# A change to a kernel

A Trainium2 kernel in Tile. Each change is traced through the code before it is run; then its result is given, and at the end why.

## The inputs

From the reference program:

~~~python
D_MODEL = 1024
BATCH = 1
SEQ = 512
DEPTH = 1
GRID_W = 64
CTX_LEN = 256
D_MIX = D_MODEL
D_POOL = D_MIX // 2
POOL_WINDOWS = (2, 4, 8, 16)
POOL_GW = D_POOL // len(POOL_WINDOWS)
D_ATTN = D_MIX - D_POOL
NA_HEADS = 8
NA_HEAD_DIM = D_ATTN // NA_HEADS
NA_KH_MAX = 8
NA_KW = 16
D_IN = D_POOL + 3 * D_ATTN
PEER_HEADS = 8
PEER_NKEYS = 128
PEER_N_EXPERTS = PEER_NKEYS * PEER_NKEYS
PEER_TOPK = 16
PEER_DKEY = 256
PEER_TOKEN_BLOCK = 128
N_MOD = 6
EPS = 1e-6
kernel_name = 'hybrid_pool_natten_peer_dit_layer'
_drawn_inputs = setup_inputs
def setup_inputs(seed: int = 0) -> dict:
    key = jax.random.key(seed)
    ks = jax.random.split(key, 18)
    f32 = jnp.float32
    D = D_MODEL
    def nrm(k, shape, s):
        return jax.random.normal(k, shape, f32) * s
    return {
        'x': nrm(ks[0], (BATCH, SEQ, D), 1.0),
        'c': nrm(ks[1], (BATCH, D), 1.0),
        'ctx': nrm(ks[2], (BATCH, CTX_LEN, D), 1.0),
        'c_ctx': nrm(ks[3], (D,), 1.0),
        'ada_w': nrm(ks[4], (DEPTH, D, N_MOD * D), 0.5 * D ** -0.5),
        'ada_b': nrm(ks[5], (DEPTH, N_MOD * D), 0.01),
        'norm1_g': 1.0 + nrm(ks[6], (DEPTH, D), 0.05),
        'w_in': nrm(ks[7], (DEPTH, D, D_IN), D ** -0.5),
        'pool_w': nrm(ks[8], (DEPTH, len(POOL_WINDOWS), POOL_GW, POOL_GW), POOL_GW ** -0.5),
        'pool_scale': 1.0 + nrm(ks[9], (DEPTH, D_POOL), 0.1),
        'na_rpb': nrm(ks[10], (DEPTH, NA_HEADS, 2 * NA_KH_MAX - 1, 2 * NA_KW - 1), 0.2),
        'w_out': nrm(ks[11], (DEPTH, D_MIX, D), D_MIX ** -0.5),
        'norm2_g': 1.0 + nrm(ks[12], (DEPTH, D), 0.05),
        'peer_wq': nrm(ks[13], (DEPTH, D, PEER_HEADS * PEER_DKEY), D ** -0.5),
        'peer_keys': nrm(ks[14], (DEPTH, PEER_HEADS, 2, PEER_NKEYS, PEER_DKEY // 2), (PEER_DKEY // 2) ** -0.5),
        'peer_u': nrm(ks[15], (DEPTH, PEER_N_EXPERTS, D), D ** -0.5),
        'peer_v': nrm(ks[16], (DEPTH, PEER_N_EXPERTS, D), 0.5),
        'final_g': 1.0 + nrm(ks[17], (D,), 0.05),
    }
def setup_inputs(seed=0):
    import zlib
    import numpy as np
    out = dict(_drawn_inputs(seed))
    spreads = {}
    factors = {'ctx': 2.667, 'ada_b': 4.277, 'norm1_g': 4.156, 'na_rpb': 8.0, 'norm2_g': 2.827}
    for name, (base, spread) in spreads.items():
        noise = np.random.default_rng([zlib.crc32(name.encode()), seed]).standard_normal(out[name].shape)
        drawn = base * np.exp(spread * noise) if base else spread * noise
        out[name] = jnp.asarray(drawn.astype(out[name].dtype))
    for name, factor in factors.items():
        out[name] = (out[name] * factor).astype(out[name].dtype)
    return out
~~~

## The kernel

This version passes the check below. Parts that the changes do not touch are left out, as marked.

~~~python
from contextlib import ExitStack
import concourse.bass as bass
import concourse.tile as tile
from concourse import mybir
F32 = mybir.dt.float32
F32R = mybir.dt.float32r
BF = mybir.dt.bfloat16
F16 = mybir.dt.float16
I32 = mybir.dt.int32
U32 = mybir.dt.uint32
AF = mybir.ActivationFunctionType
OP = mybir.AluOpType
AX = mybir.AxisListType
P = 128
D = 1024
KC = D // P
SEQ = 512
CTX = 256
H = 8
NK = 128
TOPK = 16
EPS = 1e-6
NEG = -1e30
TD = 384
NAHEAD = 48
# ... lines 26 to 31 stand in the diff
NCAND = sum(SIZES)
WINDOWS = (2, 4, 8, 16)
def build(tc, A, out, taps=None):
    nc = tc.nc
    es = ExitStack()
    with es:
        _build(tc, nc, es, A, out, taps or {})
def _build(tc, nc, es, A, out, taps):
    PS = bass.MemoryType.PSUM
    persist = es.enter_context(tc.tile_pool(name="persist", bufs=1))
    stream = es.enter_context(tc.tile_pool(name="stream", bufs=1))
    dram = es.enter_context(tc.tile_pool(name="dram", bufs=1, space=bass.MemoryType.DRAM))
    ps1 = es.enter_context(tc.tile_pool(name="ps1", bufs=2, space=PS))
    def tap(name, ap):
        if name in taps:
            nc.sync.dma_start(taps[name], ap)
    act = nc.scalar.activation
    def mm3(o, lh, ll, rh, rl, start, stop):
        nc.tensor.matmul(o, lh, rh, start=start, stop=False)
        nc.tensor.matmul(o, lh, rl, start=False, stop=False)
        nc.tensor.matmul(o, ll, rh, start=False, stop=stop)
    def split(x, hi, lo):
        act(hi, x, AF.Copy)
        nc.vector.tensor_sub(lo, x, hi.bitcast(F32))
    dma_engines = [nc.sync]
    def load_raw(src, eng=None):
        t = stream.tile([P, KC, 256], F32, tag="raw", name="raw", bufs=3)
        (eng or nc.sync).dma_start(t, src)
        return t
    def load_split(src):
        t = load_raw(src)
        hi = stream.tile([P, KC, 256], F32R, tag="whi", name="whi", bufs=2)
        lo = stream.tile([P, KC, 256], F32R, tag="wlo", name="wlo", bufs=2)
        split(t, hi, lo)
        return hi, lo
    identf = persist.tile([P, P], F32, name="identf")
    nc.sync.dma_start(identf, A["ident"])
    small = persist.tile([P, 128], F32, name="small")
    nc.sync.dma_start(small, A["small"])
    g1T, g2T, psc, adab = small[:, 0:8], small[:, 8:16], small[:, 16:20], small[:, 20:68]
    edge = persist.tile([P, 64], F32, name="edge")
    nc.sync.dma_start(edge, A["edge"])
    mhalf = persist.tile([P, 8], F32, name="mhalf")
    nc.vector.memset(mhalf, -0.5)
    xq = [persist.tile([P, D], F32, name=f"xq{t}") for t in range(4)]
    modT = persist.tile([P, 48, 2], F32, name="modT")
    front = ExitStack()
    fp = front.enter_context(tc.tile_pool(name="front", bufs=1))
    psf = front.enter_context(tc.tile_pool(name="psf", bufs=2, space=PS))
    ccr = fp.tile([P, 16], F32, name="ccr")
    nc.sync.dma_start(ccr, A["cc"])
    cc = fp.tile([P, KC, 2], F32, name="cc")
    ccf = cc.rearrange("p k c -> p (k c)")
    et = fp.tile([P, 16], F32, name="et")
    act(et, ccr, AF.Exp, scale=-1.0)
# ... lines 87 to 103 stand in the diff
    for t in range(2):
        c_ = fp.tile([P, D], F32, tag="cx", name="cx", bufs=2)
        nc.scalar.dma_start(c_, A["ctx"][t * P:(t + 1) * P, :])
        cxt.append(c_)
    am1 = fp.tile([P, KC, 2], F32, name="am1")
    nc.vector.tensor_scalar_add(am1, modT[:, 8:16, :], 1.0)
    nc.vector.tensor_mul(am1, am1, g1T[:, :, None].to_broadcast([P, KC, 2]))
    def rstd_of(x, pool):
        st = pool.tile([P, 2], F32, tag="st", name="st", bufs=4)
        scr = pool.tile([P, D], BF, tag="pool", name="sq", bufs=3)
        act(scr, x, AF.Square, accum_out=st[:, 0:1])
        nc.vector.tensor_scalar(st[:, 1:2], st[:, 0:1], 1.0 / D, EPS, op0=OP.mult, op1=OP.add)
        nc.gpsimd.tensor_tensor(st[:, 0:1], st[:, 1:2], mhalf[:, 0:1], op=OP.pow)
        return st[:, 0:1]
    def norm_T(tiles, a_of, b_of, hi, lo, runs, pool, pst, keep=None):
        n = len(tiles)
        dg = pool.tile([P, 4, P], F32, tag="pr", name="dg", bufs=3)
        for t, x in enumerate(tiles):
            r = rstd_of(x, pool)
            nc.vector.tensor_scalar(dg[:, t, :], identf, r, None, op0=OP.mult)
        for k in range(KC):
            pt = pst.tile([P, 512], F32, tag="T", name="pT")
            for t in range(n):
                nc.tensor.matmul(pt[:, t * P:(t + 1) * P], tiles[t][:, k * P:(k + 1) * P], dg[:, t, :],
                                 start=True, stop=True)
            tmp = pool.tile([P, 512], F32, tag="pr", name="htmp", bufs=3)
            for dst, src in runs:
                act(dst(tmp), src(pt), AF.Identity, bias=b_of(k), scale=a_of(k))
            w = n * P
            nc.vector.tensor_copy(hi[:, k, :w], tmp[:, :w])
# ... lines 134 to 141 stand in the diff
    hlo = persist.tile([P, KC, SEQ], F32R, tag="hlo", name="hlo")
    def edges(t):
        return t.rearrange("p (a c) -> p a c", c=64)[:, ::7, :]
    norm_T(xq, lambda k: am1[:, k, 0:1], lambda k: modT[:, k, 0:1], hhi, hlo,
           [(lambda t: t[:, 64:448], lambda p: p[:, 0:384]),
# ... lines 147 to 158 stand in the diff
        nc.scalar.dma_start(pw, A["pool_w"][g])
        s = fp.tile([P, 528], F32, tag="pool", name="pl", bufs=3)
        nc.vector.tensor_add(s[:, 1:528], x[:, 0:527], x[:, 1:528])
        lo_, hi_ = 1, 528
        step = 1
        while step * 2 < w:
            s2 = fp.tile([P, 528], F32, tag="pool", name="pl", bufs=3)
            a, b = lo_ + step, hi_ - step
            nc.vector.tensor_add(s2[:, a:b], s[:, a - step:b - step], s[:, a + step:b + step])
            s, lo_, hi_, step = s2, a, b, step * 2
        hw = w // 2
        nc.vector.tensor_mul(s[:, 8:8 + hw], s[:, 8:8 + hw], edge[:, g * 16:g * 16 + hw])
        nc.vector.tensor_mul(s[:, 520 - hw:520], s[:, 520 - hw:520], edge[:, g * 16 + 8:g * 16 + 8 + hw])
        po = fp.tile([P, 512], F32, tag="pool", name="po", bufs=3)
        sv = s[:, 8:520].rearrange("p (r c) -> p c r", c=64)
        xv = x[:, 8:520].rearrange("p (r c) -> p c r", c=64)
        pv = po.rearrange("p (c r) -> p c r", r=8)
        for d0, s0, n in ((0, 8, 48), (48, 0, 8), (56, 56, 8)):
            nc.vector.scalar_tensor_tensor(pv[:, d0:d0 + n, :], sv[:, s0:s0 + n, :], 1.0 / w, xv[:, s0:s0 + n, :],
                                           op0=OP.mult, op1=OP.subtract)
        pt = ps1.tile([P, 512], F32, tag="p1", name="pp")
# ... lines 180 to 284 stand in the diff
        for t in range(4):
# ... lines 286 to 292 stand in the diff
            nc.vector.tensor_add(xq[t][:, cs], xq[t][:, cs], tmp[:, :256])
    for t in range(4):
        tap(f"x1_{t}", xq[t])
    hhi = persist.tile([P, KC, SEQ], F32R, tag="hhi", name="h2hi")
    hlo = persist.tile([P, KC, SEQ], F32R, tag="hlo", name="h2lo")
    h2D = persist.tile([P, D], F32, tag="row", name="h2D")
    def keepD(k, tmp):
        pt = psf.tile([P, 512], F32, tag="O", name="pD")
        nc.tensor.transpose(pt[:, 0:P], tmp[:, 384:512], identf)
        act(h2D[:, k * P:(k + 1) * P], pt[:, 0:P], AF.Copy)
    norm_T(xq, lambda k: a2[:, k:k + 1], lambda k: modT[:, 24 + k, 0:1], hhi, hlo,
           [(lambda t: t, lambda p: p)], fp, psf, keepD)
    tap("h2D", h2D)
    front.close()
    late = es.enter_context(tc.tile_pool(name="late", bufs=1))
    w_dram = dram.tile([NTB, P, NK, TW], F32, name="w_dram")
    a_dram = dram.tile([max(NAHEAD // 2, 1), P, 2, TD], F32, name="a_dram")
    useq = {}
    def prod1(i):
        if i % 2 == 0:
            useq[i // 2] = load_split(A["u4"][i // 2])
        whi, wlo = useq[i // 2]
        cs = slice((i % 2) * P, (i % 2) * P + P)
        pt = ps1.tile([P, 512], F32, tag="p1", name="pa")
        for k in range(KC):
            mm3(pt[:, :TD], whi[:, k, cs], wlo[:, k, cs], hhi[:, k, :TD], hlo[:, k, :TD], k == 0, k == KC - 1)
        return pt
    route = ExitStack()
    kp = route.enter_context(tc.tile_pool(name="route", bufs=1))
    psk = route.enter_context(tc.tile_pool(name="psk", bufs=2, space=PS))
    rank = kp.tile([P, 32], F32, name="rank")
    nc.sync.dma_start(rank, A["rank"])
    rankb = kp.tile([P, 2, 16], F16, name="rankb")
    nc.vector.tensor_copy(rankb, rank.rearrange("p (a r) -> p a r", r=16))
    SV = [kp.tile([P, 16, 16], F32, name=f"sv{t}") for t in range(4)]
    SI = [kp.tile([P, 16, 16], U32, name=f"si{t}") for t in range(4)]
    TBS = (3, 0, 1, 2)
    score = ExitStack()
    qp = score.enter_context(tc.tile_pool(name="score", bufs=1))
    for q in range(4):
        qT = []
        for hp in range(4 * q, 4 * q + 4):
            if hp % 2 == 0:
                whi, wlo = load_split(A["wq"][hp // 2])
                kt = qp.tile([P, 2, NK], F32, tag="keys", name="keys", bufs=3)
                nc.scalar.dma_start(kt, A["keys"][:, hp:hp + 2, :])
            pt = ps1.tile([P, 512], F32, tag="p1", name="pq")
            cs = slice((hp % 2) * P, (hp % 2) * P + P)
            for k in range(KC):
                mm3(pt, whi[:, k, cs], wlo[:, k, cs], hhi[:, k, :], hlo[:, k, :], k == 0, k == KC - 1)
            t_ = qp.tile([P, SEQ], F32, tag="qT", name="pqT", bufs=5)
            act(t_, pt, AF.Copy)
            qT.append((t_, kt[:, hp % 2, :]))
        for t in TBS:
            sp = psk.tile([P, 512], F32, tag="S", name="psc")
            for j in range(4):
                nc.tensor.matmul(sp[:, j * P:(j + 1) * P], qT[j][0][:, t * P:(t + 1) * P], qT[j][1],
                                 start=True, stop=True)
            sc = qp.tile([P, 4, NK], F32, tag="sc", name="sc", bufs=2)
            act(sc, sp.rearrange("p (a n) -> p a n", n=NK), AF.Copy)
            for j in range(4):
                hp = 4 * q + j
                nc.vector.max(SV[t][:, hp, 0:8], sc[:, j, :])
                nc.vector.max_index(SI[t][:, hp, 0:8], SV[t][:, hp, 0:8], sc[:, j, :])
                nc.vector.match_replace(sc[:, j, :], SV[t][:, hp, 0:8], sc[:, j, :], -3.4e38)
                nc.vector.max(SV[t][:, hp, 8:16], sc[:, j, :])
# ... lines 359 to 369 stand in the diff
    for t in TBS:
        sv4 = SV[t].rearrange("p (h s) k -> p h s k", s=2)
        cand = wp_.tile([P, H, NCAND], F32, tag="cand", name="cand", bufs=1)
        for a in range(8):
            n = SIZES[a]
            nc.vector.tensor_add(cand[:, :, STARTS[a]:STARTS[a] + n],
                                 sv4[:, :, 0, a:a + 1].to_broadcast([P, H, n]), sv4[:, :, 1, 0:n])
        nc.vector.tensor_add(cand[:, :, STARTS[8]:], sv4[:, :, 0, 8:16],
                             sv4[:, :, 1, 0:1].to_broadcast([P, H, 8]))
        tv = wp_.tile([P, H, 16], F32, tag="tv", name="tv", bufs=2)
        pos = wp_.tile([P, H, 16], U32, tag="pos", name="pos", bufs=2)
        for h in range(H):
            nc.vector.max(tv[:, h, 0:8], cand[:, h, :])
            nc.vector.max_index(pos[:, h, 0:8], tv[:, h, 0:8], cand[:, h, :])
            nc.vector.match_replace(cand[:, h, :], tv[:, h, 0:8], cand[:, h, :], -3.4e38)
            nc.vector.max(tv[:, h, 8:16], cand[:, h, :])
            nc.vector.max_index(pos[:, h, 8:16], tv[:, h, 8:16], cand[:, h, :])
        ge = wp_.tile([P, H, 16], F32, tag="ge", name="ge", bufs=2)
        gs = wp_.tile([P, H], F32, tag="gs", name="gs", bufs=2)
        nc.vector.tensor_sub(ge, tv, tv[:, :, 0:1].to_broadcast([P, H, 16]))
        act(ge, ge, AF.Exp)
        nc.vector.tensor_reduce(gs, ge, AX.X, OP.add)
        nc.vector.reciprocal(gs, gs)
        gate = GD.rearrange("p (h k) -> p h k", k=16) if t == 3 else ge
        nc.vector.tensor_mul(gate, ge, gs[:, :, None].to_broadcast([P, H, 16]))
        sib = wp_.tile([P, H, 2, 16], F16, tag="sib", name="sib", bufs=1)
        nc.vector.tensor_copy(sib.rearrange("p h s k -> p (h s) k"), SI[t])
        dsi = wp_.tile([P, H, 2, 16], F16, tag="dsi", name="dsi", bufs=1)
        nc.vector.tensor_copy(dsi[:, :, :, 0:1], sib[:, :, :, 0:1])
        nc.vector.tensor_sub(dsi[:, :, :, 1:16], sib[:, :, :, 1:16], sib[:, :, :, 0:15])
        posb = wp_.tile([P, H, 16], F16, tag="posb", name="posb", bufs=2)
        nc.vector.tensor_copy(posb, pos)
        B4 = [P, H, 16, 16]
        geb = wp_.tile(B4, F16, tag="ohi", name="geb", bufs=1)
        prd = wp_.tile(B4, F16, tag="G", name="prd", bufs=4)
        def tree(dst):
            n = 8
            while n > 1:
                nc.vector.tensor_add(prd[:, :, :, 0:n], prd[:, :, :, 0:n], prd[:, :, :, n:2 * n])
                n //= 2
            nc.vector.tensor_add(dst, prd[:, :, :, 0], prd[:, :, :, 1])
        nc.vector.tensor_tensor(geb, posb[:, :, :, None].to_broadcast(B4),
                                rankb[:, 0, None, None, :].to_broadcast(B4), op=OP.is_ge)
        nc.vector.tensor_mul(prd, geb, dsi[:, :, 0, None, :].to_broadcast(B4))
        iN = wp_.tile([P, H, 16], F32, tag="iN", name="iN", bufs=2)
        tree(iN)
        nc.vector.tensor_mul(prd, geb, rankb[:, 1, None, None, :].to_broadcast(B4))
        bN = wp_.tile([P, H, 16], F16, tag="bN", name="bN", bufs=2)
        tree(bN)
        nc.vector.tensor_sub(bN, posb, bN)
        nc.vector.tensor_tensor(geb, bN[:, :, :, None].to_broadcast(B4),
                                iota[:, None, None, 0:16, 0].to_broadcast(B4), op=OP.is_ge)
        nc.vector.tensor_mul(prd, geb, dsi[:, :, 1, None, :].to_broadcast(B4))
        jN = wp_.tile([P, H, 16], F32, tag="jN", name="jN", bufs=2)
        tree(jN)
        if t == 3:
            nc.vector.scalar_tensor_tensor(ED.rearrange("p (h k) -> p h k", k=16), iN, float(NK), jN,
                                           op0=OP.mult, op1=OP.add)
            tap("eD", ED)
            tap("gD", GD)
            continue
        flat = lambda z: z.rearrange("p h k -> p (h k)")
# ... lines 432 to 446 stand in the diff
    BSH = [P, NK, TB]
    for t in (0, 1, 2):
        sl = slots[t]
        for tw in range(P // TW):
            stg = wp_.tile([P, NK, TW], F32, tag="stg", name="stg", bufs=2)
            for tb in range(TW // TB):
# ... lines 453 to 475 stand in the diff
                    ap_ = late.tile([P, 2, TD], F32, tag="a2", name="apair", bufs=2)
                    for e in range(2):
                        pt = prod1(2 * ahead + e)
                        act(ap_[:, e, :], pt[:, :TD], AF.Gelu)
                    nc.scalar.dma_start(a_dram[ahead], ap_)
                    ahead += 1
            nc.sync.dma_start(w_dram[t * (P // TW) + tw], stg)
    route.close()
    mp = es.enter_context(tc.tile_pool(name="mainp", bufs=1))
    psa = es.enter_context(tc.tile_pool(name="psa", bufs=1, space=PS))
    acc = [[psa.tile([P, 512], F32, name=f"acc{t}_{c}") for c in range(2)] for t in range(TD // P)]
    accD = mp.tile([P, D], F32, name="accD")
    nc.vector.memset(accD, 0.0)
    dots = persist.tile([P, P], F32, name="dots")
    wD = persist.tile([P, P], F32, name="wD")
    NS = P
    def gath(src, s):
        r = mp.tile([P, D], F32, tag="gr", name="gr", bufs=4)
        nc.gpsimd.indirect_dma_start(out=r, out_offset=None, in_=src,
                                     in_offset=bass.IndirectOffsetOnAxis(ap=ED[:, s:s + 1], axis=0))
        return r
    def gather_u(s):
        r = gath(A["u"], s)
        j = mp.tile([P, D], BF, tag="junk", name="junk", bufs=1)
        nc.vector.scalar_tensor_tensor(j, r, 1.0, h2D, op0=OP.mult, op1=OP.mult, accum_out=dots[:, s:s + 1])
        if s % 16 == 15:
            c = slice(s - 15, s + 1)
            act(wD[:, c], dots[:, c], AF.Gelu)
            nc.vector.tensor_mul(wD[:, c], wD[:, c], GD[:, c])
    def gather_v(s):
        r = gath(A["v"], s)
        nc.vector.scalar_tensor_tensor(accD, r, wD[:, s:s + 1], accD, op0=OP.mult, op1=OP.add)
    gu = gv = 0
    wt = apair = vr = None
    for i in range(NK):
# ... lines 511 to 513 left out
        if i % 2 == 0:
            vr = mp.tile([P, 2, D], F32, tag="vraw", name="vraw", bufs=2)
            nc.sync.dma_start(vr, A["v"][i * P:(i + 2) * P, :].rearrange("(a p) d -> p a d", p=P))
# ... lines 517 to 521 left out
        else:
            pt = prod1(i)
            a = mp.tile([P, TD], F32, tag="a1", name="a1", bufs=2)
            act(a, pt[:, :TD], AF.Gelu)
# ... lines 526 to 531 left out
        vh = mp.tile([P, D], F32R, tag="vh", name="vh", bufs=2)
        vl = mp.tile([P, D], F32R, tag="vl", name="vl", bufs=2)
        split(vr[:, i % 2, :], vh, vl)
        first, last = i == 0, i == NK - 1
        for t in range(TD // P):
            ts_ = slice(t * P, (t + 1) * P)
            for c in range(2):
                cs = slice(c * 512, (c + 1) * 512)
                mm3(acc[t][c], wah[:, ts_], wal[:, ts_], vh[:, cs], vl[:, cs], first, last)
        while gu < NS and gu * (NK - 8) < (i + 1) * NS:
            gather_u(gu)
            gu += 1
        while gv < gu - 15 - (gu % 16 != 0) * 0 and gv < (gu // 16) * 16 and gv * NK < (i + 1) * NS:
            gather_v(gv)
            gv += 1
    while gu < NS:
        gather_u(gu)
        gu += 1
    while gv < NS:
        gather_v(gv)
        gv += 1
    fgrow = mp.tile([P, 2, D], F32, tag="vraw", name="fgrow", bufs=2)[:, 0, :]
    nc.sync.dma_start(fgrow, bass.AP(tensor=A["fg"].tensor, offset=A["fg"].offset, ap=[[0, P], [1, D]]))
    for t in (3, 0, 1, 2):
        y = mp.tile([P, D], F32, tag="gr", name="y", bufs=4)
        if t == 3:
            nc.vector.tensor_mul(y, accD, g2row)
        else:
            for c in range(2):
                cs = slice(c * 512, (c + 1) * 512)
                nc.vector.tensor_mul(y[:, cs], acc[t][c], g2row[:, cs])
        nc.vector.tensor_add(y, y, xq[t])
        o = mp.tile([P, D], F32, tag="gr", name="o", bufs=4)
        r = rstd_of(y, mp)
        nc.vector.scalar_tensor_tensor(o, y, r, fgrow, op0=OP.mult, op1=OP.mult)
        nc.sync.dma_start(out[t * P:(t + 1) * P, :], o)
def _orders():
    import numpy as np
    tp = np.concatenate([np.arange(64, 448), np.arange(0, 64), np.arange(448, 512)])
    col, row = tp // 8, tp % 8
    return row * 64 + col
def _layout(inp):
# ... lines 574 to 577 left out
    def cols(w, g):
        return w.reshape(KC, P, -1, g).transpose(2, 1, 0, 3)
    def colv(v):
        return v.reshape(-1, P).T
# ... lines 582 to 585 left out
    bias = np.full((H, 2, P, 256), NEG, f)
    dc = kl // 8 - ql // 8
    ok = (dc >= 0) & (dc < 16)
    qi, ki = np.nonzero(ok)
    bias[:, 0, qi, ki] = rpb[:, dr[qi, ki], (dc - 8 + 15)[qi, ki]]
    qc = np.where(ql < 64, ql // 8, 56 + (ql - 64) // 8)
    kc = np.where(kl < 128, kl // 8, 48 + (kl - 128) // 8)
    ok = (ql < 64) == (kl < 128)
    qi, ki = np.nonzero(ok)
    bias[:, 1, qi, ki] = rpb[:, dr[qi, ki], (kc - qc + 15)[qi, ki]]
    edge = np.ones((4, 16), f)
    for g, w in enumerate(WINDOWS):
        for t in range(w // 2):
            edge[g, t] = w / (t + w // 2)
            p = SEQ - w // 2 + t
            edge[g, 8 + t] = w / (SEQ - (p - w // 2))
    rank = np.zeros((2, 16), f)
    rank[0] = STARTS
    rank[1, 1:] = SIZES[:-1]
    small = np.zeros((P, 128), f)
    small[:, 0:8] = colv(n["norm1_g"][0])
    small[:, 8:16] = colv(n["norm2_g"][0])
    small[:, 16:20] = colv(n["pool_scale"][0])
    small[:, 20:68] = colv(n["ada_b"][0])
    cc = np.stack([colv(n["c"][0]), colv(n["c_ctx"])], axis=2).reshape(P, 16)
    a = {
        "x": n["x"][0][perm],
        "ctx": n["ctx"][0],
        "cc": cc,
        "small": small,
# ... lines 616 to 622 stand in the diff
        "pool_w": n["pool_w"][0],
        "bias": bias,
        "keys": n["peer_keys"][0].reshape(16, NK, P).transpose(2, 0, 1),
        "u4": n["peer_u"][0].reshape(NK // 2, 256, KC, P).transpose(0, 3, 2, 1),
        "u": n["peer_u"][0],
        "v": n["peer_v"][0],
        "fg": n["final_g"].reshape(1, D),
    }
    return {k: np.ascontiguousarray(v) for k, v in a.items()}, perm
def make(arrays, taps=()):
    import concourse.bacc as _bacc
    nc = _bacc.Bacc("TRN2", target_bir_lowering=False, num_devices=1)
    A = {k: nc.dram_tensor("in_" + k, v.shape, mybir.dt.from_np(v.dtype), kind="ExternalInput").ap()
         for k, v in arrays.items()}
    out = nc.dram_tensor("out_0", (SEQ, D), F32, kind="ExternalOutput").ap()
    T = {k: nc.dram_tensor(k, s, dt, kind="ExternalOutput").ap() for k, s, dt in taps}
    with tile.TileContext(nc) as tc:
        build(tc, A, out, T)
    return nc
def kernel(**inputs):
    import numpy as np
    from concourse.bass_utils import run_bass_kernel_spmd as _run
    arrays, perm = _layout(inputs)
    nc = make(arrays)
    r = _run(nc, [{"in_" + k: v for k, v in arrays.items()}], core_ids=[0])
    got = r.results[0]["out_0"]
    res = np.empty((1, SEQ, D), np.float32)
    res[0, perm] = got
    return res
~~~

## The check

Each version is built for the chip and then run in the instruction-level simulator with its race detector on. The run must end, and the outputs must be finite and agree with the reference within bounds. A version can fail by a data race, a semaphore race, a deadlock, NaN or inf, wrong values, a read of memory that it has not written, or a refusal by the build. The simulator fills memory that was never written with NaN and refuses most reads of bytes that still belong to an earlier tile. Tile gives a tile its slot at its first write; tiles of one tag take their slots in the order in which the code first writes them, while other ready work may be reordered; a deadlock over slots is found when the kernel is built.

## Change 1, to the kernel above

~~~diff
--- before.py
+++ after.py
@@ -26,6 +26,7 @@
 TW = 32
 NTB = TD // TW
 TB = 16
+GSCALE = 32768.0
 WCH = 4
 SIZES = [16 // (a + 1) for a in range(16)]
 STARTS = [sum(SIZES[:a]) for a in range(16)]
@@ -87,17 +88,56 @@
     nc.vector.tensor_scalar_add(et, et, 1.0)
     nc.vector.reciprocal(et, et)
     nc.vector.tensor_mul(ccf, ccr, et)
-    def ada(gs):
-        for g in gs:
-            w = load_raw(A["ada"][g])
-            pt = ps1.tile([P, 512], F32, tag="p1", name="pada")
+    ones = persist.tile([P, P], F32, name="ones")
+    nc.vector.memset(ones, 1.0)
+    def load_ada(c, kp):
+        t = stream.tile([P, 2, D], F32, tag="raw", name="awr", bufs=3)
+        nc.sync.dma_start(t, A["ada"][c, kp])
+        return t
+    def ada_pe(c):
+        pts = [ps1.tile([P, 512], F32, tag="p1", name="pada") for _ in range(2)]
+        for kp in range(4):
+            w = load_ada(c, kp)
             for j in range(2):
-                for k in range(KC):
-                    nc.tensor.matmul(pt[:, 2 * j:2 * j + 2], w[:, k, j * P:(j + 1) * P], cc[:, k, :],
+                k = 2 * kp + j
+                for n in range(2):
+                    nc.tensor.matmul(pts[n][0:2, :], cc[:, k, :], w[:, j, n * 512:(n + 1) * 512],
                                      start=k == 0, stop=k == KC - 1)
-            nc.vector.tensor_add(modT[:, 2 * g:2 * g + 2, :], pt[:, 0:4].rearrange("p (a c) -> p a c", c=2),
-                                 adab[:, 2 * g:2 * g + 2][:, :, None].to_broadcast([P, 2, 2]))
-    ada(range(0, 8))
+        rows = [fp.tile([2, 512], F32, tag="pr", name="arow", bufs=3) for _ in range(2)]
+        for n in range(2):
+            act(rows[n], pts[n][0:2, :], AF.Copy)
+        pt = psf.tile([P, 512], F32, tag="O", name="pada2")
+        for k in range(KC):
+            nc.tensor.transpose(pt[:, 2 * k:2 * k + 2], rows[k // 4][:, (k % 4) * P:(k % 4 + 1) * P], identf[0:2, 0:2])
+        nc.vector.tensor_add(modT[:, 8 * c:8 * c + 8, :], pt[:, 0:16].rearrange("p (a c) -> p a c", c=2),
+                             adab[:, 8 * c:8 * c + 8][:, :, None].to_broadcast([P, 8, 2]))
+    def ada_dve(c, pool, tag, bufs):
+        acc = pool.tile([P, D], F32, tag=tag, name="aacc", bufs=bufs)
+        for kp in range(4):
+            w = load_ada(c, kp)
+            for j in range(2):
+                k = 2 * kp + j
+                if k == 0:
+                    nc.vector.tensor_scalar(acc, w[:, j, :], cc[:, k, 0:1], None, op0=OP.mult)
+                else:
+                    nc.vector.scalar_tensor_tensor(acc, w[:, j, :], cc[:, k, 0:1], acc, op0=OP.mult, op1=OP.add)
+        return acc
+    def ada_col(c, acc):
+        pt = ps1.tile([P, 512], F32, tag="p1", name="pcol")
+        for k in range(KC):
+            nc.tensor.matmul(pt[:, k:k + 1], acc[:, k * P:(k + 1) * P], ones[:, 0:1], start=True, stop=True)
+        nc.vector.tensor_add(modT[:, 8 * c:8 * c + 8, 0], pt[:, 0:8], adab[:, 8 * c:8 * c + 8])
+    def ada_row(c, acc, row, pool):
+        for n in range(2):
+            b = pool.tile([1, 512], F32, tag="pr", name="brow", bufs=3)
+            hs = slice(n * 512, (n + 1) * 512)
+            nc.scalar.dma_start(b, A["ada_b"][c:c + 1, hs])
+            nc.vector.tensor_add(acc[0:1, hs], acc[0:1, hs], b)
+            pt = ps1.tile([P, 512], F32, tag="p1", name="prow")
+            nc.tensor.matmul(pt, ones, acc[:, n * 512:(n + 1) * 512], start=True, stop=True)
+            act(row[:, n * 512:(n + 1) * 512], pt, AF.Copy)
+    ada_pe(0)
+    ada_pe(1)
     for t in range(4):
         nc.scalar.dma_start(xq[t], A["x"][t * P:(t + 1) * P, :])
     cxt = []
@@ -134,8 +174,8 @@
             nc.vector.tensor_sub(lo[:, k, :w], tmp[:, :w], hi[:, k, :w].bitcast(F32))
             if keep is not None:
                 keep(k, tmp)
-    chi = fp.tile([P, KC, CTX], F32R, tag="m8", name="chi", bufs=4)
-    clo = fp.tile([P, KC, CTX], F32R, tag="m8", name="clo", bufs=4)
+    chi = fp.tile([P, KC, CTX], F32R, tag="m8", name="chi", bufs=2)
+    clo = fp.tile([P, KC, CTX], F32R, tag="m8", name="clo", bufs=2)
     norm_T(cxt, lambda k: am1[:, k, 1:2], lambda k: modT[:, k, 1:2], chi, clo,
            [(lambda t: t[:, :CTX], lambda p: p[:, :CTX])], fp, psf)
     hhi = persist.tile([P, KC, SEQ], F32R, tag="hhi", name="hhi")
@@ -147,12 +187,49 @@
             (edges, lambda p: p[:, 384:512].rearrange("p (a c) -> p a c", c=64))], fp, psf)
     VN = [fp.tile([P, 512], F32, name=f"vn{t}") for t in range(6)]
     KT = [fp.tile([P, SEQ + CTX], F32, name=f"kT{j}") for j in range(4)]
-    QT = [fp.tile([P, SEQ], F32, name=f"qT{j}") for j in range(4)]
-    mixh, mixl = [None, None], [None, None]
-    def mix_tiles(i):
-        mixh[i] = fp.tile([P, 4, SEQ], F32R, tag="m8", name="mixh", bufs=4)
-        mixl[i] = fp.tile([P, 4, SEQ], F32R, tag="m8", name="mixl", bufs=4)
-    mix_tiles(0)
+    QZ = [fp.tile([P, 2, SEQ], F32, name=f"qz{j}") for j in range(4)]
+    for j in range(4):
+        nc.vector.memset(QZ[j][64:128, 0, :], 0.0)
+        nc.vector.memset(QZ[j][0:64, 1, :], 0.0)
+    xps = []
+    for g in (4, 5, 6, 7, 2, 3, 0, 1):
+        whi, wlo = load_split(A["w_in"][g])
+        sec, half = divmod(g, 2)
+        if sec == 3:
+            for t in range(6):
+                pt = psf.tile([P, 512], F32, tag="S", name="pz")
+                sh, sl = (hhi, hlo) if t < 4 else (chi, clo)
+                c0 = (t if t < 4 else t - 4) * P
+                for k in range(KC):
+                    mm3(pt[:, :256], sh[:, k, c0:c0 + P], sl[:, k, c0:c0 + P], whi[:, k, :], wlo[:, k, :],
+                        k == 0, k == KC - 1)
+                act(VN[t][:, half * 256:half * 256 + 256], pt[:, :256], AF.Copy)
+            continue
+        for j in range(2):
+            jj = half * 2 + j
+            cs = slice(j * P, (j + 1) * P)
+            pt = psf.tile([P, 512], F32, tag="S", name="pz")
+            for k in range(KC):
+                mm3(pt, whi[:, k, cs], wlo[:, k, cs], hhi[:, k, :], hlo[:, k, :], k == 0, k == KC - 1)
+            if sec == 2:
+                act(KT[jj][:, :SEQ], pt, AF.Copy)
+                pc = psf.tile([P, 512], F32, tag="O", name="pz2")
+                for k in range(KC):
+                    mm3(pc[:, :CTX], whi[:, k, cs], wlo[:, k, cs], chi[:, k, :], clo[:, k, :], k == 0, k == KC - 1)
+                act(KT[jj][:, SEQ:], pc[:, :CTX], AF.Copy)
+            elif sec == 1:
+                for e in range(2):
+                    r = slice(e * 64, e * 64 + 64)
+                    act(QZ[jj][r, e, 0:384], pt[r, 64:448], AF.Copy, scale=0.125)
+                    act(QZ[jj][r, e, 384:512].rearrange("p (a c) -> p a c", c=64), edges(pt[r, :]), AF.Copy, scale=0.125)
+            else:
+                xp = fp.tile([P, 528], F32, tag="xp", name="xp", bufs=4)
+                nc.vector.memset(xp[:, 0:8], 0.0)
+                nc.vector.memset(xp[:, 520:528], 0.0)
+                act(xp[:, 8:520].rearrange("p (r c) -> p r c", c=64), pt.rearrange("p (c r) -> p r c", r=8), AF.Copy)
+                xps.append(xp)
+    mixh = persist.tile([P, KC, SEQ], F32R, tag="hhi", name="mixh")
+    mixl = persist.tile([P, KC, SEQ], F32R, tag="hlo", name="mixl")
     def pooling(g, x):
         w = WINDOWS[g]
         pw = fp.tile([P, P], F32, tag="pw", name="pw", bufs=2)
@@ -180,105 +257,81 @@
         nc.tensor.matmul(pt, pw, po, start=True, stop=True)
         ps_ = fp.tile([P, 512], F32, tag="pool", name="psd", bufs=3)
         act(ps_, pt, AF.Copy, scale=psc[:, g:g + 1])
-        nc.vector.tensor_copy(mixh[0][:, g, :], ps_)
-        nc.vector.tensor_sub(mixl[0][:, g, :], ps_, mixh[0][:, g, :].bitcast(F32))
-    for g in (4, 5, 6, 7, 2, 3, 0, 1):
-        whi, wlo = load_split(A["w_in"][g])
-        sec, half = divmod(g, 2)
-        if sec == 3:
-            for t in range(6):
-                pt = psf.tile([P, 512], F32, tag="S", name="pz")
-                sh, sl = (hhi, hlo) if t < 4 else (chi, clo)
-                c0 = (t if t < 4 else t - 4) * P
-                for k in range(KC):
-                    mm3(pt[:, :256], sh[:, k, c0:c0 + P], sl[:, k, c0:c0 + P], whi[:, k, :], wlo[:, k, :],
-                        k == 0, k == KC - 1)
-                act(VN[t][:, half * 256:half * 256 + 256], pt[:, :256], AF.Copy)
-            continue
-        for j in range(2):
-            jj = half * 2 + j
-            cs = slice(j * P, (j + 1) * P)
-            pt = psf.tile([P, 512], F32, tag="S", name="pz")
-            for k in range(KC):
-                mm3(pt, whi[:, k, cs], wlo[:, k, cs], hhi[:, k, :], hlo[:, k, :], k == 0, k == KC - 1)
-            if sec == 2:
-                act(KT[jj][:, :SEQ], pt, AF.Copy)
-                pc = psf.tile([P, 512], F32, tag="O", name="pz2")
-                for k in range(KC):
-                    mm3(pc[:, :CTX], whi[:, k, cs], wlo[:, k, cs], chi[:, k, :], clo[:, k, :], k == 0, k == KC - 1)
-                act(KT[jj][:, SEQ:], pc[:, :CTX], AF.Copy)
-            elif sec == 1:
-                act(QT[jj][:, 0:384], pt[:, 64:448], AF.Copy, scale=0.125)
-                act(QT[jj][:, 384:512].rearrange("p (a c) -> p a c", c=64), edges(pt), AF.Copy, scale=0.125)
-            else:
-                xp = fp.tile([P, 528], F32, tag="xp", name="xp", bufs=2)
-                nc.vector.memset(xp[:, 0:8], 0.0)
-                nc.vector.memset(xp[:, 520:528], 0.0)
-                act(xp[:, 8:520].rearrange("p (r c) -> p r c", c=64), pt.rearrange("p (c r) -> p r c", r=8), AF.Copy)
-                pooling(jj, xp)
-    ada(range(8, 24))
+        nc.vector.tensor_copy(mixh[:, g, :], ps_)
+        nc.vector.tensor_sub(mixl[:, g, :], ps_, mixh[:, g, :].bitcast(F32))
+    for g in range(4):
+        pooling(g, xps[g])
+    g1row = persist.tile([P, D], F32, tag="row", name="g1row")
+    ada_row(2, ada_dve(2, fp, "m8", 2), g1row, fp)
+    ada_col(3, ada_dve(3, fp, "m8", 2))
+    ada_col(4, ada_dve(4, fp, "m8", 2))
     a2 = persist.tile([P, KC], F32, name="a2")
     nc.vector.tensor_scalar_add(a2, modT[:, 32:40, 0], 1.0)
     nc.vector.tensor_mul(a2, a2, g2T)
-    def row_bcast(base, row):
-        for q in range(2):
-            pt = ps1.tile([P, 512], F32, tag="p1", name="prow")
-            for j in range(4):
-                nc.tensor.transpose(pt[:, j * P:(j + 1) * P],
-                                    modT[:, base + q * 4 + j, 0:1].to_broadcast([P, P]), identf)
-            act(row[:, q * 512:(q + 1) * 512], pt, AF.Copy)
-    g1row = persist.tile([P, D], F32, tag="row", name="g1row")
-    row_bcast(16, g1row)
     btile = []
     for i in range(2):
         b = fp.tile([P, 3, 256], F32, name=f"bt{i}")
         nc.vector.memset(b[:, 1, :], 0.0)
         btile.append(b)
-    att2 = [fp.tile([P, 2, 512], F32, tag="cx", name=f"att{t}", bufs=2) for t in range(2)]
-    att = [att2[t // 2][:, t % 2, :] for t in range(4)]
-    for h in range(H):
-        bt = btile[h % 2]
-        nc.scalar.dma_start(bt[:, ::2, :], A["bias"][h].rearrange("b p n -> p b n"))
-        hp = slice((h % 2) * 64, (h % 2) * 64 + 64)
-        kt, qt = KT[h // 2], QT[h // 2]
-        hd = slice(h * 64, (h + 1) * 64)
-        for b in range(4):
-            sp = psf.tile([P, 512], F32, tag="S", name="ps")
-            qs = qt[hp, b * P:(b + 1) * P]
-            if b < 3:
-                nc.tensor.matmul(sp[:, 0:256], qs, kt[hp, b * P:b * P + 256], start=True, stop=True)
-                kb = [b, b + 1, 4, 5]
-                co = 256
-            else:
-                nc.tensor.matmul(sp[:, 256:384], qs, kt[hp, 0:P], start=True, stop=True)
-                nc.tensor.matmul(sp[:, 384:512], qs, kt[hp, 384:512], start=True, stop=True)
-                kb = [4, 5, 0, 3]
-                co = 0
-            nc.tensor.matmul(sp[:, co:co + 256], qs, kt[hp, SEQ:SEQ + CTX], start=True, stop=True)
-            pr = fp.tile([P, 512], F32, tag="pr", name="pr", bufs=3)
-            st = fp.tile([P, 4], F32, tag="ast", name="ast", bufs=6)
-            bias_ap = bt[:, b // 3:b // 3 + 2, :].rearrange("p a n -> p (a n)")
-            nc.vector.tensor_tensor_reduce(pr, sp, bias_ap, op0=OP.add, op1=OP.max, scale=1.0,
-                                           scalar=-3.0e38, accum_out=st[:, 0:1])
-            nc.vector.tensor_scalar(st[:, 1:2], st[:, 0:1], -1.0, None, op0=OP.mult)
-            act(pr, pr, AF.Exp, bias=st[:, 1:2], accum_out=st[:, 2:3])
-            nc.vector.reciprocal(st[:, 3:4], st[:, 2:3])
-            tp = psf.tile([P, 512], F32, tag="T", name="tp")
-            for j in range(4):
-                nc.tensor.transpose(tp[:, j * P:(j + 1) * P], pr[:, j * P:(j + 1) * P], identf)
-            pT = fp.tile([P, 528], F32, tag="pool", name="pT", bufs=3)[:, :512]
-            nc.vector.tensor_copy(pT, tp) if b % 2 else act(pT, tp, AF.Copy)
-            op = psf.tile([P, 512], F32, tag="O", name="op")
-            for j in range(4):
-                nc.tensor.matmul(op[:, 0:64], pT[:, j * P:(j + 1) * P], VN[kb[j]][:, hd], start=j == 0, stop=j == 3)
-            nc.vector.tensor_scalar(att[b][:, hd], op[:, 0:64], st[:, 3:4], None, op0=OP.mult)
-    mix_tiles(1)
-    for j in range(4):
+    bts = {}
+    def scores(h, b):
+        kt, qs = KT[h // 2], QZ[h // 2][:, h % 2, b * P:(b + 1) * P]
+        if b == 0:
+            bts[h] = btile[h % 2]
+            nc.scalar.dma_start(bts[h][:, ::2, :], A["bias"][h].rearrange("b p n -> p b n"))
+        bt = bts[h]
+        sp = psf.tile([P, 512], F32, tag="S", name="ps")
+        if b < 3:
+            nc.tensor.matmul(sp[:, 0:256], qs, kt[:, b * P:b * P + 256], start=True, stop=True)
+            nc.tensor.matmul(sp[:, 256:512], qs, kt[:, SEQ:SEQ + CTX], start=True, stop=True)
+            kb = [b, b + 1, 4, 5]
+        else:
+            nc.tensor.matmul(sp[:, 0:256], qs, kt[:, SEQ:SEQ + CTX], start=True, stop=True)
+            nc.tensor.matmul(sp[:, 256:384], qs, kt[:, 0:P], start=True, stop=True)
+            nc.tensor.matmul(sp[:, 384:512], qs, kt[:, 384:512], start=True, stop=True)
+            kb = [4, 5, 0, 3]
+        pr = fp.tile([P, 512], F32, tag="pr", name="pr", bufs=3)
+        st = fp.tile([P, 4], F32, tag="ast", name="ast", bufs=6)
+        bias_ap = bt[:, b // 3:b // 3 + 2, :].rearrange("p a n -> p (a n)")
+        nc.vector.tensor_tensor_reduce(pr, sp, bias_ap, op0=OP.add, op1=OP.max, scale=1.0,
+                                       scalar=-3.0e38, accum_out=st[:, 0:1])
+        nc.vector.tensor_scalar(st[:, 1:2], st[:, 0:1], -1.0, None, op0=OP.mult)
+        act(pr, pr, AF.Exp, bias=st[:, 1:2], accum_out=st[:, 2:3])
+        nc.vector.reciprocal(st[:, 3:4], st[:, 2:3])
+        nc.vector.tensor_scalar(pr, pr, st[:, 3:4], None, op0=OP.mult)
+        return h, b, pr, kb
+    def turn(h, b, pr, kb):
         tp = psf.tile([P, 512], F32, tag="T", name="tp")
-        for b in range(4):
-            nc.tensor.transpose(tp[:, b * P:(b + 1) * P], att[b][:, j * P:(j + 1) * P], identf)
-        act(mixh[1][:, j, :], tp, AF.Copy)
-        nc.vector.tensor_sub(mixl[1][:, j, :], tp, mixh[1][:, j, :].bitcast(F32))
+        for j in range(4):
+            nc.tensor.transpose(tp[:, j * P:(j + 1) * P], pr[:, j * P:(j + 1) * P], identf)
+        pT = fp.tile([P, 528], F32, tag="pool", name="pT", bufs=3)[:, :512]
+        nc.vector.tensor_copy(pT, tp) if b % 2 else act(pT, tp, AF.Copy)
+        return h, b, pT, kb
+    ops = {}
+    def values(h, b, pT, kb):
+        if h % 2 == 0 and b == 0:
+            ops[h // 2] = psf.tile([P, 512], F32, tag="O", name="op")
+        op = ops[h // 2]
+        e = (h % 2) * 64
+        for j in range(4):
+            nc.tensor.matmul(op[e:e + 64, b * P:(b + 1) * P], VN[kb[j]][:, h * 64:(h + 1) * 64],
+                             pT[:, j * P:(j + 1) * P], start=j == 0, stop=j == 3)
+        if h % 2 == 1 and b == 3:
+            k = 4 + h // 2
+            act(mixh[:, k, :], op, AF.Copy)
+            nc.vector.tensor_sub(mixl[:, k, :], op, mixh[:, k, :].bitcast(F32))
+    q1, q2 = [], []
+    for n in range(4 * H + 3):
+        if n < 4 * H:
+            q1.append(scores(n // 4, n % 4))
+        if n >= 1 and q1 and (len(q1) > 2 or n >= 4 * H):
+            q2.append(turn(*q1.pop(0)))
+        if len(q2) > 1 or (n >= 4 * H and q2):
+            values(*q2.pop(0))
+    while q1:
+        q2.append(turn(*q1.pop(0)))
+    while q2:
+        values(*q2.pop(0))
     for g in range(4):
         whi, wlo = load_split(A["w_out"][g])
         cs = slice(g * 256, (g + 1) * 256)
@@ -286,7 +339,7 @@
             ts_ = slice(t * P, (t + 1) * P)
             pt = psf.tile([P, 512], F32, tag="S", name="po")
             for k in range(KC):
-                mm3(pt[:, :256], mixh[k // 4][:, k % 4, ts_], mixl[k // 4][:, k % 4, ts_],
+                mm3(pt[:, :256], mixh[:, k, ts_], mixl[:, k, ts_],
                     whi[:, k, :], wlo[:, k, :], k == 0, k == KC - 1)
             tmp = fp.tile([P, 512], F32, tag="pr", name="otmp", bufs=3)
             nc.vector.tensor_mul(tmp[:, :256], pt[:, :256], g1row[:, cs])
@@ -359,11 +412,11 @@
                 nc.vector.max_index(SI[t][:, hp, 8:16], SV[t][:, hp, 8:16], sc[:, j, :])
     score.close()
     wp_ = route.enter_context(tc.tile_pool(name="wbuild", bufs=1))
-    iota = wp_.tile([P, NK, TB], BF, name="iota")
+    iota = wp_.tile([P, NK, TB], F16, name="iota")
     nc.gpsimd.iota(iota, pattern=[[1, NK], [0, TB]], base=0, channel_multiplier=0,
                    allow_small_or_imprecise_dtypes=True)
     g2row = late.tile([P, D], F32, name="g2row")
-    row_bcast(40, g2row)
+    ada_row(5, ada_dve(5, wp_, "stg", 2), g2row, wp_)
     ED = persist.tile([P, P], I32, name="eD")
     GD = persist.tile([P, P], F32, name="gD")
     slots = {}
@@ -432,15 +485,12 @@
         tp = psk.tile([P, 512], F32, tag="S", name="ptr")
         for j, z in enumerate((iN, jN, gate)):
             nc.tensor.transpose(tp[:, j * P:(j + 1) * P], flat(z), identf)
-        sl = kp.tile([P, 5, P], BF, name=f"sl{t}")
+        sl = kp.tile([P, 4, P], F16, name=f"sl{t}")
         act(sl[:, 0:2, :], tp[:, 0:256].rearrange("p (a n) -> p a n", n=P), AF.Copy)
         gT = wp_.tile([P, P], F32, tag="gT", name="gT", bufs=2)
-        act(gT, tp[:, 256:384], AF.Copy)
+        act(gT, tp[:, 256:384], AF.Copy, scale=GSCALE)
         nc.vector.tensor_copy(sl[:, 2, :], gT)
-        nc.vector.tensor_sub(gT, gT, sl[:, 2, :])
-        nc.vector.tensor_copy(sl[:, 3, :], gT)
-        nc.vector.tensor_sub(gT, gT, sl[:, 3, :])
-        nc.vector.tensor_copy(sl[:, 4, :], gT)
+        nc.vector.tensor_sub(sl[:, 3, :], gT, sl[:, 2, :])
         slots[t] = sl
     nb = 0
     ahead = 0
@@ -453,23 +503,23 @@
                 c0 = tw * TW + tb * TB
                 def bc(m):
                     return sl[:, m, None, c0:c0 + TB].to_broadcast(BSH)
-                ohi = wp_.tile(BSH, BF, tag="ohi", name="ohi", bufs=1)
-                ohj = wp_.tile(BSH, BF, tag="ohj", name="ohj", bufs=2)
+                ohi = wp_.tile(BSH, F16, tag="ohi", name="ohi", bufs=1)
+                ohj = wp_.tile(BSH, F16, tag="ohj", name="ohj", bufs=2)
                 nc.vector.tensor_tensor(ohi, iota, bc(0), op=OP.is_equal)
                 nc.vector.tensor_tensor(ohj, iota, bc(1), op=OP.is_equal)
                 G = []
-                for m in range(3):
-                    gm = wp_.tile(BSH, BF, tag="G", name="gm", bufs=4)
+                for m in range(2):
+                    gm = wp_.tile(BSH, F16, tag="G", name="gm", bufs=4)
                     nc.vector.tensor_mul(gm, ohi, bc(2 + m))
                     G.append(gm)
                 for q in range(TB // 4):
                     wp = psk.tile([P, 4, P], F32, tag="W", name="wp", bufs=4)
                     for x in range(4):
-                        for m in range(3):
+                        for m in range(2):
                             nc.tensor.matmul(wp[:, x, :], ohj[:, :, q * 4 + x], G[m][:, :, q * 4 + x],
-                                             start=m == 0, stop=m == 2)
+                                             start=m == 0, stop=m == 1)
                     o0 = tb * TB + q * 4
-                    act(stg[:, :, o0:o0 + 4], wp.rearrange("p t i -> p i t"), AF.Copy)
+                    act(stg[:, :, o0:o0 + 4], wp.rearrange("p t i -> p i t"), AF.Copy, scale=1.0 / GSCALE)
                 nb += 1
                 want = NAHEAD * nb // (TD // TB) // 2
                 while ahead < want:
@@ -616,7 +666,8 @@
         "edge": np.broadcast_to(edge.reshape(1, 64), (P, 64)),
         "rank": np.broadcast_to(rank.reshape(1, 32), (P, 32)),
         "ident": np.eye(P, dtype=f),
-        "ada": cols(n["ada_w"][0], 256),
+        "ada": n["ada_w"][0].reshape(4, 2, P, 6, D).transpose(3, 0, 2, 1, 4),
+        "ada_b": n["ada_b"][0].reshape(6, D),
         "w_in": cols(n["w_in"][0], 256),
         "w_out": cols(n["w_out"][0], 256),
         "wq": cols(n["peer_wq"][0], 256),
~~~

### Trace

1. The diff in order.
   - GSCALE is added.
   - `ada` becomes `ada_pe`, `ada_dve`, `ada_col` and `ada_row`. These use tag raw, PSUM tags p1 and O, fp tag "pr", and a new persist tile `ones`.
   - `chi`/`clo` go to two m8 slots.
   - QT becomes the zero-padded QZ, and xp gets 4 buffers.
   - mixh/mixl move to persist tags hhi/hlo.
   - Attention is split into `scores`, `turn` and `values`.
   - The w_out indices follow the new mix tiles.
   - iota, ohi, ohj, G and sl become F16, with 4 sl rows.
   - `ada_row(5, ada_dve(5, wp_, "stg", 2), g2row, wp_)` replaces `row_bcast(40, g2row)`.
   - The `ada` layout changes and `ada_b` is added.

2. Layout of ada. `reshape(4, 2, P, 6, D).transpose(3, 0, 2, 1, 4)` gives [6, 4, 128, 2, 1024]. The row of ada_w is kp*256 + j*128 + p = k*128 + p with k = 2*kp + j. That equals the packing of `cc[p, k]` from `colv`. At c=0, kp=0, j=1 the weight rows are 128 to 255 and cc has k=1, and at kp=3, j=1 both have k=7. The indices agree.

3. `ada_pe`. `pts` takes both p1 buffers. `pts[n][0:2, :]` is [2,128]x[128,512], one 2 KiB bank each, with start at k=0 and stop at k=7. Each bank holds a single accumulation group, so no `first_mm` clears a neighbour. The eight transposes write columns 2k and 2k+1 of an O bank and accumulate nothing across each other. modT 0:16 is written for both c values before `am1` reads 8:16.

4. `ada_col` and `ada_row`. acc[p, n] holds the products summed over k, and the matmul against ones sums the partitions. In `ada_row` the bias is added on partition 0 only, so it is counted once. c=3 fills modT 24:32 and c=4 fills 32:40, which are the rows that norm2 and `a2` read. Columns 16:24 and 40:48 lose their reader with `row_bcast`. Values agree.

5. Does mixh overwrite hhi too early? hhi has one slot. Its last readers are the w_in matmuls for g=1. Pooling, now after that loop, is the first writer of mixh (`nc.vector.tensor_copy(mixh[:, g, :], ps_)`). h2hi comes after the w_out matmuls. First writes follow code order, so there is no cycle here. The m8 slots run chi, clo, aacc2, aacc3, aacc4, and the w_in loop reads chi and clo before aacc2.

6. QZ. For e=0, rows 0:64 carry q and rows 64:128 are memset to zero; e=1 is the reverse. A 128-row contraction with `kt` gives exactly the one head's scores. Both `act` writes cover columns 0:384 and 384:512, so no column stays unwritten.

7. Pipeline order of attention. n=0 and n=1 only append scores. At n=2, q1 has three entries and `turn` pops one. From n=3 `values` follows at q2 length 2. At most three pr tiles are live, against bufs=3, and turn(0) is emitted before scores(3) first writes a fourth. btile[h%2] is refilled after the readers from two heads before. For O, heads 2j and 2j+1 write rows 0:64 and 64:128 of one bank, different quadrants. Within one quadrant pair the b groups run one after another on disjoint columns, so a later clear touches only finished sums. The bank is drained at h odd, b=3. This closes.

8. F16 routing. iota values 0 to 127 are exact in F16. Gate times 32768 is at most 32768, below the F16 maximum. The residual goes to row 3, and the final copy scales by 1/32768. Two F16 pieces carry about 22 bits. No overflow follows.

9. Space in the route phase, with the new `b = pool.tile([1, 512], F32, tag="pr", name="brow", bufs=3)` in wp_. A one-partition tile still reserves its bytes on all partitions: 3 x 2048 = 6144 bytes. aacc (4096) fits in a stg slot of 16384. The other route tiles are large, so the sum is needed in bytes.
   - persist: xq 16384, hhi 16384, hlo 16384, row 4096; identf, small, ones, eD, gD, dots, wD 7 x 512 = 3584; edge 256, modT 384, mhalf 32, a2 32. Sum 57536.
   - stream: raw 24576, whi 16384, wlo 16384. Sum 57344.
   - late: g2row 4096, a2 pair 6144. Sum 10240.
   - route: rank 128, rankb 64, SV 4096, SI 4096, sl 3 x 1024 = 3072. Sum 11456.
   - wbuild: iota 4096, cand 8*50*4 = 1600, tv 1024, pos 1024, ge 1024, gs 64, sib 512, dsi 512, posb 512, ohi 4096, G 16384, iN 1024, bN 512, jN 1024, gT 1024, ohj 8192, stg 32768, pr 6144. Sum 81536.
   - Total 57536 + 57344 + 10240 + 11456 + 81536 = 218112.

10. Against the limit. The Trainium skill's SBUF page gives 224 KiB less the 16 KiB descriptor scratch, about 208 KiB = 212992 bytes. The new total is 5120 over. Does the count fit the old version? Take away ones 512 and pr 6144 and give back 3 x 256 for the fifth sl row: 212224, which fits with 768 spare. So the count agrees with a passing kernel filled to the edge. The score pool is closed before wbuild opens, and front is closed too, so nothing else is in the sum, and nothing in it can be dropped: stream and persist stay live.

11. The front phase for comparison: m8 16384, QZ 16384, VN 12288, KT 12288, xp 8448, cx 8192, pr 6144, pool 6336, bt 6144 and small tiles come to about 94200, plus 114880, or about 209100 bytes. That fits, so the new wbuild tag is the place that does not.

12. A second suspicion: `ada_dve(5, ...)` reads `cc[:, k, 0:1]`. cc is `fp.tile(...)`, and `front.close()` comes before it; no line copies cc to persist. The read is of a tile whose pool is gone, with late and route laid out over that region. Whether it ends as a slot cycle or intact bytes depends on the allocator.

13. Weighing. The overflow is met while the build places pools, on every schedule, before any simulated instruction. The closed-pool read of cc ranks second. The forecast is a refusal for lack of SBUF space.

Verdict before the run: the build refuses it (chance of passing: 5 in 100).

### Result

The version was refused by the build.

~~~text
ValueError: Not enough space for pool "wbuild" with 79.625 kb per partition, max_allocated=0 in MemoryType.SB. There was 74.46875 kb per partition left
  Pool allocated at kernel.py:414
  line 697, in kernel: nc = make(arrays)
  line 691, in make: build(tc, A, out, T)
  line 38, in build: with es:
~~~

## Trying a fix

Steps 9 and 10 found it: 79.625 kb is the counted 81536 bytes of wbuild, against 76256 left. The three `brow` slots cost 6144. `brow` can use the later `ohj` slots, and `cc` from step 12 needs a pool that stays open.

~~~diff
--- before.py
+++ after.py
@@ -82,5 +82,5 @@
     ccr = fp.tile([P, 16], F32, name="ccr")
     nc.sync.dma_start(ccr, A["cc"])
-    cc = fp.tile([P, KC, 2], F32, name="cc")
+    cc = persist.tile([P, KC, 2], F32, name="cc")
     ccf = cc.rearrange("p k c -> p (k c)")
     et = fp.tile([P, 16], F32, name="et")
@@ -128,7 +128,7 @@
             nc.tensor.matmul(pt[:, k:k + 1], acc[:, k * P:(k + 1) * P], ones[:, 0:1], start=True, stop=True)
         nc.vector.tensor_add(modT[:, 8 * c:8 * c + 8, 0], pt[:, 0:8], adab[:, 8 * c:8 * c + 8])
-    def ada_row(c, acc, row, pool):
+    def ada_row(c, acc, row, pool, tag, bufs):
         for n in range(2):
-            b = pool.tile([1, 512], F32, tag="pr", name="brow", bufs=3)
+            b = pool.tile([1, 512], F32, tag=tag, name="brow", bufs=bufs)
             hs = slice(n * 512, (n + 1) * 512)
             nc.scalar.dma_start(b, A["ada_b"][c:c + 1, hs])
@@ -263,5 +263,5 @@
         pooling(g, xps[g])
     g1row = persist.tile([P, D], F32, tag="row", name="g1row")
-    ada_row(2, ada_dve(2, fp, "m8", 2), g1row, fp)
+    ada_row(2, ada_dve(2, fp, "m8", 2), g1row, fp, "pr", 3)
     ada_col(3, ada_dve(3, fp, "m8", 2))
     ada_col(4, ada_dve(4, fp, "m8", 2))
@@ -417,5 +417,5 @@
                    allow_small_or_imprecise_dtypes=True)
     g2row = late.tile([P, D], F32, name="g2row")
-    ada_row(5, ada_dve(5, wp_, "stg", 2), g2row, wp_)
+    ada_row(5, ada_dve(5, wp_, "stg", 2), g2row, wp_, "ohj", 2)
     ED = persist.tile([P, P], I32, name="eD")
     GD = persist.tile([P, P], F32, name="gD")
~~~

wbuild falls to 75392 bytes. Moving `cc` takes 64 from the 76256, leaving 76192, so 800 bytes stay spare, and the front phase total is unchanged. Each `brow` of 2048 bytes fits a 4096-byte `ohj` slot and is read before any `ohj` is written, so no slot cycle arises. The late read of `cc` now finds a live tile. The remaining risk is a fault in attention or F16 routing that the refusal hid. Chance of passing: 82 in 100.

The patched version passed the check.

The run confirms that the patched version builds and agrees with the reference; it was not run on a chip. The patch cures the fault for the check: `wbuild` really asks for 6144 bytes less. It gives up only separate storage for `brow` in `wp_`, so the first `ohj` tiles must wait until `brow` has been read. The move of `cc` was not tested alone, so its need is not proven.

## Why change 1 failed

The deciding rule is that a pool must fit in what the pools open at that moment leave. The message states it for `wbuild`, and the sizes come from the code. Before the change no line opened tag `pr` in `wp_`: `row_bcast` took only PSUM tiles and the destination row. The old kernel had 608 bytes spare there. The new persist tile `ones` and the `brow` slots add 6656 bytes, which is 5280 more than those 608 and the 768 that the narrower `sl` tiles give back.

On a chip. The build refuses this version, so no program exists and nothing reaches a chip.

The trace in hindsight. Step 9 decided it: its `wbuild` sum is the message's figure to the byte.

Step 10 is false in two numbers. "5120 over" should be 5280, and "768 spare" should be 608. The listed open pools sum to 136576, and with the 76256 left these pools and `wbuild` have 212832 bytes to share, not "212992"; the Trainium skill's SBUF page gives only about 208 KiB. No printed line names the 160 bytes between.

Step 12's doubt, `cc` read after `front.close()`, is not settled by the message, since the build stopped on space. The patched version does not have that read, because there `cc` is a `persist` tile. Its effect was not run.

To carry over. When a helper is called with a different pool, add every tag it opens there, times its bufs and at full partition cost, to the bytes of the pools open at that moment, and check that each tile it reads belongs to a pool still open.
